# A change to a kernel

A Trainium2 kernel in raw Bass for eight cores. Each change is traced through the code before it is run; then its result is given, and at the end why.

## The inputs

From the reference program:

~~~python
D_MODEL = 1024
BATCH = 16
SEQ = 2048
DEPTH = 2
EPS = 1e-6
POOL_WINDOWS = (2, 4, 8, 16)
POOL_GROUPS = 4
POOL_DH = D_MODEL // 8
POOL_WIDTH = POOL_GROUPS * POOL_DH
CONV_WIDTH = D_MODEL // 2
CONV_K = 3
AB_IN = POOL_WIDTH + 3 * CONV_WIDTH
AB_OUT = POOL_WIDTH + CONV_WIDTH
SGU_CHUNK = 128
SGU_GROUPS = 4
SGU_DH = D_MODEL // 8
SGU_WIDTH = SGU_GROUPS * SGU_DH
SB_HEADS = 8
SB_DH = 64
SB_WIDTH = SB_HEADS * SB_DH
SB_BLOCK = 128
CD_IN = 2 * SGU_WIDTH + 3 * SB_WIDTH
CD_OUT = SGU_WIDTH + SB_WIDTH
D_FF = 4 * D_MODEL
N_AB = (DEPTH + 1) // 2
N_CD = DEPTH // 2
kernel_name = 'hybrid_pool_conv_sgu_stickbreak_trunk'
def setup_inputs(seed: int = 0) -> dict:
    key = jax.random.key(seed)
    ks = jax.random.split(key, 20)
    nrm = jax.random.normal
    f32 = jnp.float32
    res_scale = 1.0 / math.sqrt(2 * DEPTH)
    return {
        'x': nrm(ks[0], (BATCH, SEQ, D_MODEL), f32),
        'mix_norm_g': 1.0 + 0.01 * nrm(ks[1], (DEPTH, D_MODEL), f32),
        'mlp_norm_g': 1.0 + 0.01 * nrm(ks[2], (DEPTH, D_MODEL), f32),
        'ab_w_in': nrm(ks[3], (N_AB, D_MODEL, AB_IN), f32) * D_MODEL ** -0.5,
        'pool_w': nrm(ks[4], (N_AB, POOL_GROUPS, POOL_DH, POOL_DH), f32) * POOL_DH ** -0.5,
        'pool_scale': 1.0 + 0.02 * nrm(ks[5], (N_AB, POOL_GROUPS, POOL_DH), f32),
        'conv_w': nrm(ks[6], (N_AB, CONV_K, CONV_WIDTH), f32) * CONV_K ** -0.5,
        'conv_b': 0.01 * nrm(ks[7], (N_AB, CONV_WIDTH), f32),
        'ab_w_out': nrm(ks[8], (N_AB, AB_OUT, D_MODEL), f32) * AB_OUT ** -0.5 * res_scale,
        'cd_w_in': nrm(ks[9], (N_CD, D_MODEL, CD_IN), f32) * D_MODEL ** -0.5,
        'sgu_norm_g': 1.0 + 0.01 * nrm(ks[10], (N_CD, SGU_WIDTH), f32),
        'sgu_norm_b': 0.01 * nrm(ks[11], (N_CD, SGU_WIDTH), f32),
        'sgu_w': nrm(ks[12], (N_CD, SGU_GROUPS, SGU_CHUNK, SGU_CHUNK), f32) * SGU_CHUNK ** -0.5,
        'sgu_b': 1.0 + 0.01 * nrm(ks[13], (N_CD, SGU_GROUPS, SGU_CHUNK), f32),
        'cd_w_out': nrm(ks[14], (N_CD, CD_OUT, D_MODEL), f32) * CD_OUT ** -0.5 * res_scale,
        'mlp_w1': nrm(ks[15], (DEPTH, D_MODEL, D_FF), f32) * D_MODEL ** -0.5,
        'mlp_w2': nrm(ks[16], (DEPTH, D_FF, D_MODEL), f32) * D_FF ** -0.5 * res_scale,
        'final_norm_g': 1.0 + 0.01 * nrm(ks[17], (D_MODEL,), f32),
    }
~~~

## The kernel

This version passes the check below. Parts that the changes do not touch are left out, as marked.

~~~python
import contextlib
import numpy as np
import concourse.bass as bass
import concourse.mybir as mybir
from concourse.bass_utils import run_bass_kernel_spmd
F32 = mybir.dt.float32
BF16 = mybir.dt.bfloat16
AF = mybir.ActivationFunctionType
ALU = mybir.AluOpType
NCORES = 8
SEQ = 2048
D = 1024
NSEQ = 2
EPS = 1e-6
RING = 16
NEG = -30000.0
ENGS = ("pe", "act", "dve", "pool", "sp")
class LT:
    __slots__ = ("name", "w", "rs")
    def __init__(self, name):
        self.name = name
        self.w = None
        self.rs = []
class Op:
    __slots__ = ("eng", "fn", "waits", "dma", "chan", "val", "sig", "vc", "idx", "val2")
class Sched:
    def __init__(self, nc):
        self.nc = nc
        self.ops = {e: [] for e in ENGS}
        self.cur = {e: {} for e in ENGS}
        self.dma_gen = {}
    def alias(self, new_lts, old_lts):
        pend = []
        for t in old_lts:
            if t.w is not None:
                pend.append(t.w)
            pend.extend(t.rs)
        for t in new_lts:
            t.rs = list(t.rs) + pend
    def op(self, eng, fn, reads=(), writes=(), dma_key=None):
        o = Op()
        o.eng = eng
        o.fn = fn
        o.dma = dma_key is not None
        o.sig = o.dma
        o.idx = len(self.ops[eng])
        deps = []
        for t in reads:
            if t.w is not None:
                deps.append(t.w)
        for t in writes:
            if t.w is not None:
                deps.append(t.w)
            deps.extend(t.rs)
        cur = self.cur[eng]
        waits = []
        for d in deps:
            if (not d.dma) and (not o.dma) and d.eng == "pe" and eng == "pe":
                continue
            if cur.get(d.chan, -1) >= d.val:
                continue
            waits.append(d)
            d.sig = True
            for k, v in d.vc.items():
                if cur.get(k, -1) < v:
                    cur[k] = v
        best = {}
        for d in waits:
            if d.chan not in best or best[d.chan].val < d.val:
                best[d.chan] = d
        o.waits = list(best.values())
        if o.dma:
            g = self.dma_gen.get(dma_key, 0) + 1
            self.dma_gen[dma_key] = g
            o.chan = ("dma", dma_key)
            o.val = g
        else:
            o.chan = eng
            o.val = o.idx
        vc = dict(cur)
        vc[o.chan] = o.val
        o.vc = vc
        for t in reads:
            t.rs.append(o)
        for t in writes:
            t.w = o
            t.rs = []
        self.ops[eng].append(o)
        return o
    def emit(self, final_waits=()):
# ... lines 91 to 100 left out
        with contextlib.ExitStack() as st:
            esem = {e: st.enter_context(nc.semaphore("s_" + e)) for e in ENGS}
            dsem = {k: st.enter_context(nc.semaphore("d_%d" % i)) for i, k in enumerate(dma_keys)}
            block = st.enter_context(nc.Block())
            def semval(d):
                if d.dma:
                    return dsem[d.chan[1]], 16 * d.val
                return esem[d.eng], d.val2
# ... lines 109 to 125 left out
            block.tensor(run("pe"))
            block.scalar(run("act"))
            block.vector(run("dve"))
            block.gpsimd(run("pool"))
            block.sync(run("sp"))
HT = 1024
NT = 2
NS = 11
def _blk(W, col0):
    return np.ascontiguousarray(
        W[:, col0:col0 + 128].reshape(8, 128, 128).transpose(1, 0, 2)).reshape(128, 1024)
def _mov(W, col0):
    m = np.ascontiguousarray(
        W[:, col0:col0 + 512].reshape(8, 128, 512).transpose(1, 0, 2)).reshape(128, 4, 1024)
    return [np.ascontiguousarray(m[:, i]) for i in range(4)]
def _mlp_blocks(inp, l):
    w1 = inp["mlp_w1"][l]
    w2 = inp["mlp_w2"][l]
    out = []
    for q in range(4):
        for j in range(8):
            out.append(_blk(w1, (q * 8 + j) * 128))
        for c in range(8):
            out.append(_blk(w2[q * 1024:(q + 1) * 1024], c * 128))
    return out
def _prep_weights(inp):
# ... lines 152 to 168 left out
    blocks += _mov(w, 2048)
    assert len(blocks) == NB1
    w = inp["cd_w_out"][0]
    for c in range(8):
        blocks.append(_blk(w, c * 128))
    blocks += _mlp_blocks(inp, 1)
    wblk = np.ascontiguousarray(np.stack(blocks, 0)).astype(np.float32, copy=False)
    def col8(v):
        return v.reshape(8, 128).T
# ... lines 178 to 191 left out
    cf = np.concatenate([
        gv, rc.reshape(128, 64),
        np.tile(inp["sgu_norm_g"][0].reshape(1, 512), (128, 1)),
        np.tile(inp["sgu_norm_b"][0].reshape(1, 512), (128, 1)),
        np.tile(inp["sgu_b"][0].reshape(1, 512), (128, 1)),
# ... lines 197 to 204 left out
    tril = np.tile((j <= k).astype(np.float32), (1, 4))
    sg = np.concatenate([wT, tril], axis=1).astype(np.float32)
    return dict(wblk=wblk, cf=cf, cb=cb, sg=sg)
NB1 = 108
NB2 = 72
NBLK = NB1 + NB2
NCF = 1664
ZB = (0, 1, 2)
AVB = 3
NRMB = 4
NA = 4
WM = 0.4
WB = 0.6
WD2 = 112 + 32 * WB
WD1 = 32 * WM + WD2
LAG = 6
DB = (5, 6, 7)
class Builder:
    def __init__(self):
        nc = self.nc = bass.Bass("TRN2", target_bir_lowering=False)
        self.S = Sched(nc)
        self.xT = nc.dram_tensor("xT", [NSEQ, D, SEQ], F32, kind="ExternalInput").ap()
        self.wblk = nc.dram_tensor("wblk", [NBLK, 128, 1024], F32, kind="ExternalInput").ap()
        self.cf_d = nc.dram_tensor("cf", [128, NCF], F32, kind="ExternalInput").ap()
        self.cb_d = nc.dram_tensor("cb", [128, 768], F32, kind="ExternalInput").ap()
        self.sg_d = nc.dram_tensor("sg", [128, 1024], F32, kind="ExternalInput").ap()
        self.oT = nc.dram_tensor("oT", [NSEQ, D, SEQ], F32, kind="ExternalOutput").ap()
        self.hsp = nc.dram_tensor("hsp", [NSEQ, 2, 128, 8, HT], F32, kind="Internal").ap()
        self.wbf = nc.dram_tensor("wbf", [NBLK, 128, 1024], BF16, kind="Internal").ap()
        self.L_wbf = [None] * NBLK
        self.mixd = nc.dram_tensor("mixd", [NSEQ, 2, 128, 8, HT], BF16, kind="Internal").ap()
        self.off = 16512
        self.lim = 229344
        self.tick = 0
        self.seq = 0
        self.pend = []
        self.out_ops = []
        self.blk_next = 0
        self.blk_use = 0
        self.blk_done = 0
        self.copies = []
        self.bank_rr = 0
        self.ns = 0
        self.nsq = 0
        self.nms = 0
        self.nvb = 0
        self.nab = 0
        self.nacc = {}
        self.reserved = set()
        self.flip = 0
        self.seen = set()
        self._alloc()
    def sb(self, name, shape, dt, off=None):
        n = 1
        for s in shape[1:]:
            n *= s
        nbytes = n * (4 if dt == F32 else 2)
        nbytes = (nbytes + 31) // 32 * 32
        if off is None:
            off = self.off
            self.off += nbytes
            assert self.off <= self.lim, (name, self.off)
        return self.nc.alloc_sbuf_tensor_at(name, list(shape), dt, offset=off)
    def _alloc(self):
        nc = self.nc
        sb = self.sb
        self.hT = sb("hT", [128, 8, HT], F32)
        self.xn = sb("xn", [128, 8, HT], BF16)
        self.mix = sb("mix", [128, 8, HT], BF16)
        self.xnf = sb("xnf", [128, 8, HT // 2], F32, off=self.off - 32 * HT)
        self.mixf = sb("mixf", [128, 8, HT // 2], F32, off=self.off - 16 * HT)
        self.wring = sb("wring", [128, RING, 1024], BF16)
        self.kT_off = self.off
        self.kT = sb("kT", [128, 4, SEQ], BF16)
        self.V = sb("V", [128, 16, 512], BF16)
        self.qT = sb("qT", [128, 4, HT], BF16)
        self.cf = sb("cfs", [128, NCF], F32)
        self.cb = sb("cbs", [128, 768], BF16)
        self.wmt = sb("wmt", [128, 512], BF16)
        self.sq = [sb("sq%d" % i, [128, 512], F32) for i in range(2)]
        self.acc = [sb("acc%d" % i, [128, 512], F32) for i in range(2)]
        self.accb = [sb("accb%d" % i, [128, 512], BF16) for i in range(2)]
        self.st = [sb("st%d" % i, [128, 528], F32) for i in range(NS)]
        self.vb = [sb("vb%d" % i, [128, 512], BF16) for i in range(4)]
        self.st6 = sb("st6", [128, 4, 8], F32)
        self.hc = sb("hc", [128, 4, 2], F32)
        self.hp = sb("hp", [128, 4, 16], F32)
        self.R = [sb("R%d" % i, [128, 520], F32) for i in range(2)]
        self.A = [sb("A%d" % i, [128, 512], BF16) for i in range(NA)]
        self.AT = [sb("AT%d" % i, [128, 4, 512], BF16) for i in range(3)]
        self.cc = sb("cc", [128, 16], F32)
        self.one = sb("one", [128, 512], BF16)
        self.ones = self.one[:, 0:128]
        self.qp = [sb("qp%d" % i, [128, 512], BF16) for i in range(4)]
        self.sgst = sb("sgst", [128, 1024], F32, off=self.kT_off)
        self.ps = [nc.alloc_psum_tensor("ps%d" % i, [128, 1024], F32) for i in range(4)]
        self.L_bank = [LT("bank%d" % i) for i in range(8)]
        self.L_h = [[LT("h%d_%d" % (c, t)) for t in range(NT)] for c in range(8)]
        self.L_xn = [[LT("xn%d_%d" % (c, t)) for t in range(NT)] for c in range(8)]
        self.L_mix = [[LT("mix%d_%d" % (c, t)) for t in range(NT)] for c in range(8)]
        self.L_ring = [LT("ring%d" % i) for i in range(RING)]
        self.L_k = [[LT("k%d_%d" % (a, t)) for t in range(4)] for a in range(4)]
        self.L_V = [LT("V%d" % n) for n in range(16)]
        self.L_q = [[[LT("q%d%d%d" % (a, t, h)) for h in range(2)] for t in range(NT)] for a in range(4)]
        self.L_cf, self.L_cg, self.L_cb, self.L_wmt, self.L_ones = (LT(x) for x in ("cf", "cg", "cb", "wmt", "ones"))
        self.L_sq = [LT("sq%d" % i) for i in range(2)]
        self.L_acc = [LT("acc%d" % i) for i in range(2)]
        self.L_accb = [LT("accb%d" % i) for i in range(4)]
        self.L_st = [LT("st%d" % i) for i in range(NS)]
        self.L_vb = [LT("vb%d" % i) for i in range(4)]
        self.L_st6 = [LT("st6%d" % i) for i in range(4)]
        self.L_hc = [LT("hc%d" % i) for i in range(4)]
        self.L_hp = [LT("hp%d" % i) for i in range(4)]
        self.L_R = [LT("R%d" % i) for i in range(2)]
        self.L_A = [LT("A%d" % i) for i in range(NA)]
        self.L_AT = [[LT("AT%d%d" % (i, r)) for r in range(4)] for i in range(3)]
        self.L_cc = [LT("cc%d" % i) for i in range(16)]
        self.L_Rw = [LT("Rw%d" % i) for i in range(2)]
        self.L_qp = [LT("qp%d" % i) for i in range(4)]
        self.L_sgst = LT("sgst")
        self.L_hsp = [[[[LT("hsp") for t in range(NT)] for c in range(8)] for f in range(2)] for s in range(NSEQ)]
        self.L_md = [[[[LT("md") for t in range(NT)] for c in range(8)] for f in range(2)] for s in range(NSEQ)]
    def bank_ap(self, i):
        return self.ps[i // 2][:, (i % 2) * 512:(i % 2) * 512 + 512]
    def dbank(self):
        i = DB[self.bank_rr]
        self.bank_rr = (self.bank_rr + 1) % len(DB)
        return i
    def stile(self):
        while self.ns in self.reserved:
            self.ns = (self.ns + 1) % NS
        i = self.ns
        self.ns = (self.ns + 1) % NS
        return self.st[i], self.L_st[i]
    def nextab(self, more=False):
        i = self.nab
        if more and i >= 2:
            self.nab = (i + 1) % (2 + NA)
            return self.A[i - 2], self.L_A[i - 2]
        i %= 2
        self.nab = (i + 1) % (2 + NA if more else 2)
        return self.accb[i], self.L_accb[i]
    def later(self, d, fn, key=None):
        self.pend.append((self.tick + d, self.seq, key, fn))
        self.seq += 1
    def _run(self, item):
        self.pend.remove(item)
        item[3]()
    def step(self):
        self.tick += 1
        while True:
            due = [p for p in self.pend if p[0] <= self.tick]
            if not due:
                break
            self._run(min(due, key=lambda p: p[:2]))
    def need(self, key):
        while any(p[2] == key for p in self.pend):
            self._run(min(self.pend, key=lambda p: p[:2]))
    def copy_out(self, gb, b, slot):
        self.S.op("sp", lambda e: e.dma_start(out=self.wbf[b], in_=self.wring[:, slot, :]),
                  reads=[self.L_ring[slot]], writes=[self.L_wbf[b]], dma_key=("wb", slot))
    def prefetch(self, upto=None, after=()):
        while self.blk_next < min(self.blk_done + RING, len(self.blk_seq)) and (upto is None or self.blk_next < upto):
            gb = self.blk_next
            if gb == 2:
                self.S.op("pool", lambda e: e.dma_start(out=self.cb[:], in_=self.cb_d), reads=after,
                          writes=[self.L_cb], dma_key="cb")
            self.need(("cp", gb - RING))
            slot = gb % RING
            b = self.blk_seq[gb]
            L = self.L_ring[slot]
            if self.L_wbf[b] is None:
                self.S.op("pool", (lambda slot, b: (lambda e: e.dma_start(out=self.wring[:, slot, :], in_=self.wblk[b])))(slot, b),
                          reads=after, writes=[L], dma_key=("ring", slot))
                if gb >= RING and (b < NB1 or b % 2 or b in self.seen):
                    self.L_wbf[b] = LT("wbf")
                    self.copies.append((gb, b, slot))
                self.seen.add(b)
            else:
                self.S.op("sp", (lambda slot, b: (lambda e: e.dma_start(out=self.wring[:, slot, :], in_=self.wbf[b])))(slot, b),
                          reads=[self.L_wbf[b]], writes=[L], dma_key=("hring", slot))
            self.blk_next += 1
    def take(self, n):
        self.prefetch()
        gb = self.blk_use
        self.blk_use += n
        assert self.blk_use <= self.blk_next
        for i, x in enumerate([x for x in self.copies if x[0] < self.blk_use]):
            self.copies.remove(x)
            self.later(2 + i, (lambda x: (lambda: self.copy_out(*x)))(x), ("cp", x[0]))
        return [(gb + i) % RING for i in range(n)]
    def release(self, n=1):
        self.blk_done += n
        self.prefetch()
    def group(self, pairs, evac):
        bi = self.dbank()
        ap = self.bank_ap(bi)
        n = len(pairs)
        for i, (l, r, lts) in enumerate(pairs):
            self.S.op("pe", (lambda l, r, i: (lambda pe: pe.matmul(ap, lhsT=l, rhs=r, start=(i == 0), stop=(i == n - 1))))(l, r, i),
                      reads=lts, writes=[self.L_bank[bi]])
        evac(ap, self.L_bank[bi])
        self.step()
    def wgroup(self, slot, rhs, L_rhs, t, evac, order=range(8)):
        ts = slice(t * 512, (t + 1) * 512)
        self.group([(self.wring[:, slot, k * 128:(k + 1) * 128], rhs[:, k, ts], [self.L_ring[slot], L_rhs[k][t]])
                    for k in order], evac)
    def tgroup(self, slot0, n, evac):
        ns = slice(n * 128, (n + 1) * 128)
        self.group([(self.xn[:, k, ns], self.wring[:, slot0 + k // 2, (k % 2) * 512:(k % 2) * 512 + 512],
                     [self.L_ring[slot0 + k // 2], self.L_xn[k][n // 4]]) for k in range(8)], evac)
    def setup(self):
        S = self.S
        S.op("dve", lambda e: e.memset(self.one[:], 1.0), writes=[self.L_ones])
        for t in range(NT):
            for c in range(8):
                self.load_x(0, 0, c, t, t, ("sp", "act")[c % 2])
                if t == 0 and c == 1:
                    S.op("sp", lambda e: e.dma_start(out=self.cf[:, 0:128], in_=self.cf_d[:, 0:128]),
                         writes=[self.L_cf], dma_key="cf")
        for gb in range(RING):
            self.prefetch(gb + 1, [self.L_h[(1, 3, 5, 6, 7)[min(gb, 4)]][1]])
        S.op("sp", lambda e: e.dma_start(out=self.sgst[:], in_=self.sg_d), reads=[self.L_ring[5]],
             writes=[self.L_sgst], dma_key="sgst")
        S.op("sp", lambda e: e.dma_start(out=self.cf[:, 128:NCF], in_=self.cf_d[:, 128:NCF]),
             writes=[self.L_cg], dma_key="cg")
        S.alias([x for r in self.L_k for x in r], [self.L_sgst])
# ... lines 432 to 434 left out
    def setup_late(self):
        S = self.S
        S.op("pool", lambda e: e.tensor_tensor(out=self.wmt[:], in0=self.sgst[:, 0:512], in1=self.sgst[:, 512:1024],
                                               op=ALU.mult),
             reads=[self.L_sgst], writes=[self.L_wmt])
        S.alias([x for r in self.L_k for x in r], [self.L_sgst])
    def ph(self, t):
        return t ^ self.flip
    def load_x(self, s, f, c, t, p, eng="sp", after=()):
        tok = f * HT + t * 512
        self.S.op(eng, lambda e: e.dma_start(
            out=self.hT[:, c, p * 512:(p + 1) * 512], in_=self.xT[s, c * 128:(c + 1) * 128, tok:tok + 512]),
                  reads=after, writes=[self.L_h[c][p]], dma_key=("h", c, p))
    def load_h(self, s, f, c, t, p):
        ts = slice(t * 512, (t + 1) * 512)
        self.S.op("sp", lambda e: e.dma_start(out=self.hT[:, c, p * 512:(p + 1) * 512], in_=self.hsp[s, f, :, c, ts]),
                  reads=[self.L_hsp[s][f][c][t]], writes=[self.L_h[c][p]], dma_key=("h", c, p))
    def spill_h(self, s, f, c, t):
        p = self.ph(t)
        ts = slice(t * 512, (t + 1) * 512)
        self.S.op("sp", lambda e: e.dma_start(out=self.hsp[s, f, :, c, ts], in_=self.hT[:, c, p * 512:(p + 1) * 512]),
                  reads=[self.L_h[c][p]], writes=[self.L_hsp[s][f][c][t]], dma_key=("hs", c, t))
    def load_mix(self, s, f, t, dst=None, L_dst=None):
        ts = slice(t * 512, (t + 1) * 512)
        dst, L_dst = (self.mix, self.L_mix) if dst is None else (dst, L_dst)
        self.S.op("sp", lambda e: e.dma_start(out=dst[:, :, ts], in_=self.mixd[s, f, :, :, ts]),
                  reads=[self.L_md[s][f][c][t] for c in range(8)],
                  writes=[L_dst[c][t] for c in range(8)], dma_key=("mx", t))
    def load_next(self, nxt, c, t, p):
        if nxt is None:
            return
        kind, s, f = nxt
        if kind == 1:
            self.load_x(s, f, c, t, p)
        else:
            self.load_h(s, f, c, t, p)
    def norm_chunk(self, c, t, gcol, d=1, final=None, on_pe=False, src=None, lag=3, rate=2):
        S = self.S
# ... lines 473 to 476 left out
        def h_in(k):
            if src is not None:
                return src[k][0][:, 0:512], src[k][1]
            return self.hT[:, k, p * 512:(p + 1) * 512], self.L_h[k][p]
        def square():
# ... lines 482 to 492 left out
            hin, L_hin = h_in(c)
            S.op("act", lambda e: e.activation(out=out[:], in_=hin, func=AF.Square), reads=[L_hin], writes=[L_out])
            if on_pe:
                self.later(1, lambda: last(st, out, L_out, c == 0, c == 7), key)
            elif c > 0:
                a, L_a = self.acc[st], self.L_acc[st]
                res, L_res = (a, L_a) if c < 7 else self.nextab()
                S.op("pool", lambda e: e.tensor_tensor(out=res[:], in0=a[:], in1=out[:], op=ALU.add),
                     reads=[L_a, L_out], writes=[L_res])
                if c == 7:
                    self.later(lag, lambda: last(NRMB, res, L_res, True, True), key)
        def last(bi, ab, L_ab, start, stop):
            nb = self.bank_ap(bi)
# ... lines 506 to 510 left out
            L_nb = self.L_bank[bi]
            S.op("act", lambda e: e.activation(out=nb, in_=nb, func=AF.Ln, scale=1.0 / D, bias=self.cf[:, 60:61]),
                 reads=[L_nb, self.L_cf], writes=[L_nb])
            S.op("act", lambda e: e.activation(out=nb, in_=nb, func=AF.Exp, scale=-0.5), reads=[L_nb], writes=[L_nb])
            for k in range(8):
                self.later(1 + k // rate, (lambda k: (lambda: apply(k, nb, L_nb)))(k), key)
        def apply(k, ms, L_ms):
            g = self.cf[:, gcol + k:gcol + k + 1]
            hin, L_hin = h_in(k)
            rd = [L_hin, L_ms, self.L_cf]
            if final is None:
                S.op("dve", lambda e: e.scalar_tensor_tensor(
                    out=self.xn[:, k, ts], in0=hin, scalar=g, in1=ms, op0=ALU.mult, op1=ALU.mult),
                     reads=rd, writes=[self.L_xn[k][t]])
                if src is not None and k == 7:
                    self.reserved.clear()
                return
            s, f, nxt = final
            tok = f * HT + t * 512
            dst = self.oT[s, k * 128:(k + 1) * 128, tok:tok + 512]
            if t == 1 and nxt is not None and nxt[0] == 1:
                buf, L = (self.xnf, self.L_xn) if k < 4 else (self.mixf, self.L_mix)
                m = 2 * (k % 4)
# ... lines 534 to 547 left out
        else:
            self.later(d, square, key)
    def add_h(self, c, t):
        p = self.ph(t)
        h = self.hT[:, c, p * 512:(p + 1) * 512]
        def evac(ap, L):
            self.S.op("dve", lambda e: e.tensor_tensor(out=h, in0=ap, in1=h, op=ALU.add),
                      reads=[L, self.L_h[c][p]], writes=[self.L_h[c][p]])
        return evac
    def back(self, norm=None, before=None, order=range(8), src=None):
        slots = self.take(8)
        rhs, L_rhs = (self.mix, self.L_mix) if src is None else src
        for t in range(NT):
            if before is not None:
                before(t)
            for c in range(8):
                self.wgroup(slots[c], rhs, L_rhs, t, self.add_h(c, t), order)
                if norm is not None:
                    norm(c, t)
                if t == NT - 1:
                    self.release()
                yield 1 if norm is None else WB
    def mlp(self, gcol, norm, before_last=None, after_up=None):
        S = self.S
        for q in range(4):
            slots = self.take(8)
            if q == 3 and before_last is not None:
                before_last()
            for t in range(NT):
                self.need(("xn", t))
                ts = slice(t * 512, (t + 1) * 512)
                for j in range(8):
                    def evac(ap, L, j=j, t=t, ts=ts):
                        r, L_r = self.stile()
                        S.op("act", lambda e: e.activation(out=r[:, 0:512], in_=ap, func=AF.Relu),
                             reads=[L], writes=[L_r])
                        if j % 2:
                            S.op("dve", lambda e: e.tensor_tensor(out=self.mix[:, j, ts], in0=r[:, 0:512],
                                                                  in1=r[:, 0:512], op=ALU.mult),
                                 reads=[L_r], writes=[self.L_mix[j][t]])
                        else:
                            S.op("act", lambda e: e.activation(out=self.mix[:, j, ts], in_=r[:, 0:512], func=AF.Square),
                                 reads=[L_r], writes=[self.L_mix[j][t]])
                    self.wgroup(slots[j], self.xn, self.L_xn, t, evac)
                    if t == NT - 1:
                        self.release()
                    if q == 3 and j == 7 and after_up is not None:
                        after_up(t)
                    yield 1
            last = q == 3
            yield from self.back(norm if last else None)
    def mixer0(self, s, f, first):
        S = self.S
# ... lines 601 to 605 left out
        if True:
            if True:
                for t, i in order:
                    self.need(("xn", t))
                    ts = slice(t * 512, (t + 1) * 512)
                    head = f == 0 and t == 0
                    sl = slots[4 * i:4 * i + 4]
                    xb, L_xb = self.stile()
# ... lines 614 to 621 left out
                    if head:
                        S.op("pool", (lambda u: (lambda e: e.memset(u[:, 0:2], 0.0)))(u), writes=[L_u])
                        S.op("pool", (lambda a: (lambda e: e.memset(a[:, 0:16], 0.0)))(a), writes=[L_a])
                    else:
                        S.op("pool", (lambda u, i: (lambda e: e.tensor_copy(out=u[:, 0:2], in_=self.hc[:, i, :])))(u, i),
                             reads=[self.L_hc[i]], writes=[L_u])
                        S.op("pool", (lambda a, g: (lambda e: e.tensor_copy(out=a[:, 0:16], in_=self.hp[:, g, :])))(a, g),
                             reads=[self.L_hp[g]], writes=[L_a])
                    def ev_xb(ap, L, xb=xb, L_xb=L_xb):
                        S.op("act", lambda e: e.activation(out=xb[:, 0:512], in_=ap, func=AF.Copy),
                             reads=[L], writes=[L_xb])
                    def ev_gc(ap, L, xb=xb, L_xb=L_xb, u=u, L_u=L_u, y=y, L_y=L_y, i=i, w0=w0, w1=w1, w2=w2, bb=bb):
                        S.op("dve", lambda e: e.tensor_tensor(out=u[:, 2:514], in0=ap, in1=xb[:, 0:512], op=ALU.mult),
                             reads=[L, L_xb], writes=[L_u])
                        S.op("dve", lambda e: e.tensor_scalar(out=y[:, 0:512], in0=u[:, 2:514], scalar1=w2, scalar2=bb,
                                                              op0=ALU.mult, op1=ALU.add),
                             reads=[L_u, self.L_cf], writes=[L_y])
                        S.op("dve", lambda e: e.scalar_tensor_tensor(out=y[:, 0:512], in0=u[:, 1:513], scalar=w1,
                                                                     in1=y[:, 0:512], op0=ALU.mult, op1=ALU.add),
                             reads=[L_u, L_y, self.L_cf], writes=[L_y])
                        S.op("dve", lambda e: e.scalar_tensor_tensor(out=y[:, 0:512], in0=u[:, 0:512], scalar=w0,
                                                                     in1=y[:, 0:512], op0=ALU.mult, op1=ALU.add),
                             reads=[L_u, L_y, self.L_cf], writes=[L_y])
                        S.op("pool", lambda e: e.tensor_copy(out=self.hc[:, i, :], in_=u[:, 512:514]),
                             reads=[L_u], writes=[self.L_hc[i]])
                    def ev_a(ap, L, a=a, L_a=L_a, s1=s1, L_s1=L_s1, s2=s2, L_s2=L_s2, g=g, head=head, t=t, ts=ts):
                        S.op("act", lambda e: e.activation(out=a[:, 16:528], in_=ap, func=AF.Copy),
                             reads=[L], writes=[L_a])
                        src, L_src, d, lo = a, L_a, 1, 0
                        for k in range(g + 1):
                            dst, L_dst = ((s1, L_s1), (s2, L_s2))[k % 2]
                            lo += d
                            S.op("pool", (lambda src, dst, d, lo: (lambda e: e.tensor_tensor(
                                out=dst[:, lo:528], in0=src[:, lo:528], in1=src[:, lo - d:528 - d], op=ALU.add)))(src, dst, d, lo),
                                 reads=[L_src], writes=[L_dst])
                            src, L_src = dst, L_dst
                            d *= 2
                        S.op("pool", lambda e: e.tensor_copy(out=self.hp[:, g, :], in_=a[:, 512:528]),
                             reads=[L_a], writes=[self.L_hp[g]])
                        tmp, L_tmp = (s2, L_s2) if src is s1 else (s1, L_s1)
# ... lines 662 to 665 left out
                        def pooled():
# ... lines 667 to 670 left out
                            S.op("dve", lambda e: e.scalar_tensor_tensor(
                                out=pb[:, :], in0=src[:, 16:528], scalar=1.0 / wdw, in1=a[:, 16:528],
                                op0=ALU.mult, op1=ALU.subtract),
                                 reads=[L_src, L_a], writes=[L_pb])
                            if head:
                                S.op("dve", lambda e: e.tensor_tensor(out=pb[:, 0:16], in0=tmp[:, 0:16], in1=a[:, 16:32],
                                                                      op=ALU.subtract),
                                     reads=[L_tmp, L_a], writes=[L_pb])
                        def poolmm():
                            bi = self.dbank()
                            bap = self.bank_ap(bi)
                            S.op("pe", lambda pe: pe.matmul(bap, lhsT=self.cb[:, 256 + g * 128:384 + g * 128], rhs=pb[:, :],
                                                            start=True, stop=True),
                                 reads=[self.L_cb, L_pb], writes=[self.L_bank[bi]])
                            S.op("act", lambda e: e.activation(out=self.mix[:, g, ts], in_=bap, func=AF.Copy,
                                                               scale=cf[:, 40 + g:41 + g]),
                                 reads=[self.L_bank[bi], self.L_cf], writes=[self.L_mix[g][t]])
                        self.later(3, pooled, ("m0", t))
                        self.later(8, poolmm, ("m0", t))
                    def ev_gb(ap, L, y=y, L_y=L_y, i=i, t=t, ts=ts):
                        S.op("dve", lambda e: e.tensor_tensor(out=self.mix[:, 4 + i, ts], in0=ap, in1=y[:, 0:512],
                                                              op=ALU.mult),
                             reads=[L, L_y], writes=[self.L_mix[4 + i][t]])
                    for slot, ev in zip(sl, (ev_xb, ev_gc, ev_a, ev_gb)):
                        self.wgroup(slot, self.xn, self.L_xn, t, ev)
                        if t == NT - 1:
                            self.release()
                        yield WM
    def d1a(self, s, f, normed):
        if not normed:
            for t in range(NT):
                for c in range(8):
                    self.norm_chunk(c, t, 0, c, on_pe=True)
                self.need(("xn", t))
            self.later(24, self.setup_late)
        self.need(("xs", 0))
        yield from self.mixer0(s, f, not normed)
        yield from self.back(lambda c, t: self.norm_chunk(c, t, 8, int(c < 7)), before=lambda t: self.need(("m0", t)),
                             order=(4, 3, 5, 2, 6, 1, 7, 0))
        def fin(c, t):
            self.norm_chunk(c, t, 16, int(c < 7))
            self.spill_h(s, f, c, t)
        yield from self.mlp(8, fin)
    def p1(self, s, f, nxt):
        S = self.S
        cf = self.cf
        gbc, bbc, bsb = cf[:, 128:640], cf[:, 640:1152], cf[:, 1152:1664]
        def sgu_b(n, vt, L_vt, vnb, L_vnb):
            t = n // 4
            ns = slice(n * 128, (n + 1) * 128)
            bj = self.dbank()
            bap = self.bank_ap(bj)
            def fn(pe):
                ins = None
                for g in range(4):
                    ins = pe.matmul(bap[:, g * 128:(g + 1) * 128], lhsT=vnb[:, g * 128:(g + 1) * 128],
                                    rhs=self.wmt[:, g * 128:(g + 1) * 128], start=True, stop=True,
                                    skip_group_check=True)
                return ins
            S.op("pe", fn, reads=[L_vnb, self.L_wmt], writes=[self.L_bank[bj]])
            S.op("dve", lambda e: e.tensor_tensor(out=vt[:, 0:512], in0=bap, in1=bsb, op=ALU.add),
                 reads=[self.L_bank[bj], self.L_cg], writes=[L_vt])
            S.op("dve", lambda e: e.tensor_tensor(
                out=self.mix[:, 0:4, ns], in0=vt[:, 0:512].rearrange("p (g t) -> p g t", g=4), in1=self.mix[:, 0:4, ns],
                op=ALU.mult),
                 reads=[L_vt] + [self.L_mix[g][t] for g in range(4)],
                 writes=[self.L_mix[g][t] for g in range(4)])
            if n % 4 == 3:
                ts = slice(t * 512, (t + 1) * 512)
                S.op("sp", lambda e: e.dma_start(out=self.mixd[s, f, :, 0:4, ts], in_=self.mix[:, 0:4, ts]),
                     reads=[self.L_mix[g][t] for g in range(4)], writes=[self.L_md[s][f][g][t] for g in range(4)],
                     dma_key=("cs", t))
                if t == 0 and nxt[0] == 2:
                    self.load_mix(nxt[1], nxt[2], 0)
        def ev_v(ap, L, n):
# ... lines 746 to 749 left out
            st6, L_st6 = self.st6, self.L_st6[vi]
            S.op("act", lambda e: e.activation(out=vt[:, 0:512], in_=ap, func=AF.Gelu),
                 reads=[L], writes=[L_vt])
            S.op("dve", lambda e: e.bn_stats(out=st6[:, vi, 0:6], in_=vt[:, 0:512]), reads=[L_vt], writes=[L_st6])
            S.op("dve", lambda e: e.bn_aggr(out=st6[:, vi, 6:8], in_=st6[:, vi, 0:6]), reads=[L_st6], writes=[L_st6])
            S.op("dve", lambda e: e.tensor_scalar(out=st6[:, vi, 7:8], in0=st6[:, vi, 7:8], scalar1=EPS,
                                                  scalar2=None, op0=ALU.add), reads=[L_st6], writes=[L_st6])
            S.op("pool", lambda e: e.tensor_tensor(out=st6[:, vi, 7:8], in0=st6[:, vi, 7:8], in1=cf[:, 61:62],
                                                   op=ALU.pow), reads=[L_st6, self.L_cf], writes=[L_st6])
            def norm2():
                S.op("dve", lambda e: e.tensor_scalar(out=vt[:, 0:512], in0=vt[:, 0:512], scalar1=st6[:, vi, 6:7],
                                                      scalar2=st6[:, vi, 7:8], op0=ALU.subtract, op1=ALU.mult),
                     reads=[L_vt, L_st6], writes=[L_vt])
                S.op("pool", lambda e: e.tensor_tensor(out=vt[:, 0:512], in0=vt[:, 0:512], in1=gbc, op=ALU.mult),
                     reads=[L_vt, self.L_cg], writes=[L_vt])
                S.op("pool", lambda e: e.tensor_tensor(out=vnb[:], in0=vt[:, 0:512], in1=bbc, op=ALU.add),
                     reads=[L_vt, self.L_cg], writes=[L_vnb])
            self.later(2, norm2, "sgu")
            self.later(8, lambda: sgu_b(n, vt, L_vt, vnb, L_vnb), "sgu")
        def ev_u(ap, L, g, t):
            S.op("act", lambda e: e.activation(out=self.mix[:, g, t * 512:(t + 1) * 512], in_=ap, func=AF.Gelu),
                 reads=[L], writes=[self.L_mix[g][t]])
        def ev_q(ap, L, a, t):
            S.op("act", lambda e: e.activation(out=self.qT[:, a, t * 512:(t + 1) * 512], in_=ap, func=AF.Copy, scale=0.125),
                 reads=[L], writes=self.L_q[a][t])
        def ev_k(ap, L, a, t):
            tq = 2 * f + t
            S.op("act", lambda e: e.activation(out=self.kT[:, a, tq * 512:(tq + 1) * 512], in_=ap, func=AF.Copy),
                 reads=[L], writes=[self.L_k[a][tq]])
        def ev_V(ap, L, n):
            S.op("act", lambda e: e.activation(out=self.V[:, 8 * f + n, :], in_=ap, func=AF.Copy),
                 reads=[L], writes=[self.L_V[8 * f + n]])
        def run(slot, ev, j, t):
            self.wgroup(slot, self.xn, self.L_xn, t, lambda ap, L: ev(ap, L, j, t))
# ... lines 784 to 805 left out
        for t in range(NT):
# ... lines 807 to 809 left out
            for a in range(4):
# ... lines 811 to 815 left out
                self.tgroup(slots[4], n, lambda ap, L: ev_V(ap, L, n))
                if t == 0 and a == 3:
                    self.need("sgu")
                    if nxt[0] == 2:
# ... lines 820 to 822 left out
    def d2(self, s, f, nxt, src=None):
        S = self.S
        yield from self.back(lambda c, t: self.norm_chunk(c, t, 24, int(c < 7)), src=src)
        def fin(c, t):
            if nxt is None and t == 1:
                self.norm_chunk(c, t, 32, int(c < 7), final=(s, f, nxt), on_pe=True)
            else:
                self.norm_chunk(c, t, 32, int(c < 7), final=(s, f, nxt), lag=2 if t else 3)
        def after_up(t):
            if nxt is not None and nxt[0] == 2:
                self.load_mix(nxt[1], nxt[2], t, self.xn, self.L_xn)
        def stage():
# ... lines 835 to 844 left out
            for c in range(8):
                self.norm_chunk(c, 0, 0, 7 + c, src=src, lag=3, rate=1)
        yield from self.mlp(24, fin, stage if nxt is not None and nxt[0] == 1 else None, after_up)
        if nxt is None:
            self.need(("xn", 0))
# ... lines 850 to 854 left out
    def attention(self, s, f):
        S = self.S
# ... lines 857 to 860 left out
        N = len(items)
        def info(n):
            t, a, kc, h, r = items[n]
            Tq = 2 * f + t
            pi = (4 * t + a) % 2
            diag = kc == Tq
            return t, Tq, a, kc, h, r, diag, (r + 1) * 128 if diag else 512, pi * 2 + h, pi * 8 + h * 4 + r
        def load_q(n):
            t, Tq, a, kc, h, r, diag, w, qi, j = info(n)
            ts = slice(t * 512, (t + 1) * 512)
            hp = slice(h * 64, (h + 1) * 64)
            if diag and r == 0:
                S.op("dve", lambda e: e.tensor_copy(out=self.qp[qi][hp, :], in_=self.qT[hp, a, ts]),
                     reads=[self.L_q[a][t][h]], writes=[self.L_qp[qi]])
                S.op("pool", lambda e: e.memset(self.cc[:, j:j + 4], 1.0), writes=self.L_cc[j:j + 4])
        def st1(n):
            t, Tq, a, kc, h, r, diag, w, qi, j = info(n)
            zb = ZB[n % 3]
            zp = self.bank_ap(zb)
            def zmm(pe):
                ins = pe.matmul(zp[:, 0:w], lhsT=self.qp[qi][:, r * 128:(r + 1) * 128],
                                rhs=self.kT[:, a, kc * 512:kc * 512 + w],
                                start=True, stop=not diag, skip_group_check=True)
                if diag:
                    ins = pe.matmul(zp[:, w - 128:w], lhsT=ident, rhs=negm, start=False, stop=True,
                                    skip_group_check=True)
                return ins
            S.op("pe", zmm, reads=[self.L_k[a][kc], self.L_qp[qi], self.L_cb], writes=[self.L_bank[zb]])
            S.op("act", lambda e: e.activation(out=zp[:, 0:w], in_=zp[:, 0:w], func=AF.Sigmoid, scale=-1.0),
                 reads=[self.L_bank[zb]], writes=[self.L_bank[zb]])
        def st2(n):
            t, Tq, a, kc, h, r, diag, w, qi, j = info(n)
            zb = ZB[n % 3]
            zp = self.bank_ap(zb)
            R, L_R = self.R[n % 2], self.L_R[n % 2]
            S.op("dve", lambda e: e.tensor_tensor_scan(
                out=R[:, 0:w][:, ::-1], data0=zp[:, 0:w][:, ::-1], data1=self.one[:, 0:w],
                initial=self.cc[:, j:j + 1], op0=ALU.mult, op1=ALU.min),
                 reads=[self.L_bank[zb], self.L_cc[j], self.L_ones], writes=[L_R])
            S.op("act", lambda e: e.activation(out=R[:, w:w + 1], in_=self.cc[:, j:j + 1], func=AF.Copy),
                 reads=[self.L_cc[j]], writes=[self.L_Rw[n % 2]])
        def st3(n):
            t, Tq, a, kc, h, r, diag, w, qi, j = info(n)
            R, L_R = self.R[n % 2], self.L_R[n % 2]
            A, L_A = self.A[n % NA], self.L_A[n % NA]
            if kc > 0:
                S.op("pool", lambda e: e.tensor_copy(out=self.cc[:, j:j + 1], in_=R[:, 0:1]),
                     reads=[L_R], writes=[self.L_cc[j]])
            S.op("pool", lambda e: e.tensor_tensor(out=A[:, 0:w], in0=R[:, 1:w + 1], in1=R[:, 0:w], op=ALU.subtract),
                 reads=[L_R, self.L_Rw[n % 2]], writes=[L_A])
            ai = (n // 4) % 3
            nb = w // 128
            S.op("sp", lambda e: e.dma_start_transpose(
                out=self.AT[ai][:, 0:nb, r * 128:(r + 1) * 128], in_=A[:, 0:w]),
                 reads=[L_A], writes=[self.L_AT[ai][r]], dma_key=("at", ai, r))
        def st4(n):
            t, Tq, a, kc, h, r, diag, w, qi, j = info(n)
            if h == 0 or r < 3:
                return
            ts = slice(t * 512, (t + 1) * 512)
            avp = self.bank_ap(AVB)
            ai = ((n // 4 - 1) % 3, (n // 4) % 3)
            def avmm(pe):
                ins = None
                for b in range(4):
                    c0 = b * 128 if diag else 0
                    for i in range(2):
                        ins = pe.matmul(avp[i * 64:(i + 1) * 64, c0:512],
                                        lhsT=self.V[:, kc * 4 + b, a * 128 + i * 64:a * 128 + (i + 1) * 64],
                                        rhs=self.AT[ai[i]][:, b, c0:512], start=diag and b == 0,
                                        stop=kc == 0 and b == 3, skip_group_check=True)
                return ins
            S.op("pe", avmm, reads=[self.L_V[kc * 4 + b] for b in range(4)] + self.L_AT[ai[0]] + self.L_AT[ai[1]],
                 writes=[self.L_bank[AVB]])
            if kc == 0:
                S.op("act", lambda e: e.activation(out=self.qT[:, a, ts], in_=avp[:, :], func=AF.Copy),
                     reads=[self.L_bank[AVB]], writes=self.L_q[a][t])
                S.op("sp", lambda e: e.dma_start(out=self.mixd[s, f, :, 4 + a, ts], in_=self.qT[:, a, ts]),
                     reads=self.L_q[a][t], writes=[self.L_md[s][f][4 + a][t]], dma_key=("ds", a, t))
        def pre():
            load_q(0)
            load_q(1)
        def slot(n):
            if n + 2 < N:
                load_q(n + 2)
            if 0 <= n - LAG < N:
                st4(n - LAG)
            if 0 <= n - 2 < N:
                st3(n - 2)
            if 0 <= n - 1 < N:
                st2(n - 1)
            if n < N:
                st1(n)
        return N + LAG, slot, pre
    def build(self):
        segs = [(1, 0, 0), (1, 0, 1), (2, 0, 0), (1, 1, 0), (1, 1, 1), (2, 0, 1), (2, 1, 0), (2, 1, 1)]
        self.blk_seq = []
        for kind, s, f in segs:
            self.blk_seq += list(range(NB1)) if kind == 1 else list(range(NB1, NBLK))
        nxt = dict(zip(segs, segs[1:] + [None]))
        self.setup()
        def window(gens, total, att, part=0.97):
            n, done, k = 0, 0, 0
            if att is not None:
                n, slot, pre = self.attention(*att)
                pre()
            for gen in gens:
                for w in gen:
                    done += w
                    while k < n and k < n * done / (part * total):
                        slot(k)
                        k += 1
            assert k == n, (k, n, done)
        A, B = 0, 1
        window([self.d1a(A, 0, False), self.p1(A, 0, nxt[(1, A, 0)])], 1, None)
        window([self.d1a(A, 1, True)], WD1, (A, 0))
        window([self.p1(A, 1, nxt[(1, A, 1)])], 1, None)
        window([self.d2(A, 0, nxt[(2, A, 0)]), self.d1a(B, 0, True)], WD1 + WD2, (A, 1))
        window([self.p1(B, 0, nxt[(1, B, 0)])], 1, None)
        window([self.d1a(B, 1, True)], WD1, (B, 0))
        window([self.p1(B, 1, nxt[(1, B, 1)])], 1, None)
        window([self.d2(A, 1, nxt[(2, A, 1)]), self.d2(B, 0, nxt[(2, B, 0)], (self.xn, self.L_xn))], 2 * WD2, (B, 1), 0.9)
        window([self.d2(B, 1, None, (self.xn, self.L_xn))], 1, None)
        assert self.blk_use == len(self.blk_seq)
        self.S.emit(final_waits=self.out_ops)
        return self.nc
_CACHE = {}
# ... lines 988 to 1005 left out
~~~

## The check

Each version is built for the chip and then run in the instruction-level simulator with its race detector on. The run must end, and the outputs must be finite and agree with the reference within bounds. A version can fail by a data race, a semaphore race, a deadlock, NaN or inf, wrong values, a read of memory that it has not written, or a refusal by the build. The simulator fills memory that was never written with NaN and refuses most reads of bytes that still belong to an earlier tile.

## Change 1, to the kernel above

~~~diff
--- before.py
+++ after.py
@@ -232,6 +232,7 @@
         self.hsp = nc.dram_tensor("hsp", [NSEQ, 2, 128, 8, HT], F32, kind="Internal").ap()
         self.wbf = nc.dram_tensor("wbf", [NBLK, 128, 1024], BF16, kind="Internal").ap()
         self.L_wbf = [None] * NBLK
+        self.L_cast = [LT("cast%d" % i) for i in range(8)]
         self.mixd = nc.dram_tensor("mixd", [NSEQ, 2, 128, 8, HT], BF16, kind="Internal").ap()
         self.off = 16512
         self.lim = 229344
@@ -252,7 +253,6 @@
         self.nacc = {}
         self.reserved = set()
         self.flip = 0
-        self.seen = set()
         self._alloc()
     def sb(self, name, shape, dt, off=None):
         n = 1
@@ -319,7 +319,7 @@
         self.L_A = [LT("A%d" % i) for i in range(NA)]
         self.L_AT = [[LT("AT%d%d" % (i, r)) for r in range(4)] for i in range(3)]
         self.L_cc = [LT("cc%d" % i) for i in range(16)]
-        self.L_Rw = [LT("Rw%d" % i) for i in range(2)]
+        self.L_Ac = [LT("Ac%d" % i) for i in range(NA)]
         self.L_qp = [LT("qp%d" % i) for i in range(4)]
         self.L_sgst = LT("sgst")
         self.L_hsp = [[[[LT("hsp") for t in range(NT)] for c in range(8)] for f in range(2)] for s in range(NSEQ)]
@@ -363,6 +363,10 @@
     def copy_out(self, gb, b, slot):
         self.S.op("sp", lambda e: e.dma_start(out=self.wbf[b], in_=self.wring[:, slot, :]),
                   reads=[self.L_ring[slot]], writes=[self.L_wbf[b]], dma_key=("wb", slot))
+    def cast_out(self, b):
+        self.L_wbf[b] = LT("wbf")
+        self.S.op("pool", lambda e: e.dma_start(out=self.wbf[b], in_=self.wblk[b]), writes=[self.L_wbf[b], self.L_cast[b % 8]],
+                  dma_key=("cast", b % 8))
     def prefetch(self, upto=None, after=()):
         while self.blk_next < min(self.blk_done + RING, len(self.blk_seq)) and (upto is None or self.blk_next < upto):
             gb = self.blk_next
@@ -376,10 +380,9 @@
             if self.L_wbf[b] is None:
                 self.S.op("pool", (lambda slot, b: (lambda e: e.dma_start(out=self.wring[:, slot, :], in_=self.wblk[b])))(slot, b),
                           reads=after, writes=[L], dma_key=("ring", slot))
-                if gb >= RING and (b < NB1 or b % 2 or b in self.seen):
+                if gb >= RING:
                     self.L_wbf[b] = LT("wbf")
                     self.copies.append((gb, b, slot))
-                self.seen.add(b)
             else:
                 self.S.op("sp", (lambda slot, b: (lambda e: e.dma_start(out=self.wring[:, slot, :], in_=self.wbf[b])))(slot, b),
                           reads=[self.L_wbf[b]], writes=[L], dma_key=("hring", slot))
@@ -703,6 +706,9 @@
                     self.norm_chunk(c, t, 0, c, on_pe=True)
                 self.need(("xn", t))
             self.later(24, self.setup_late)
+        if (s, f) == (0, 1):
+            for i in range(NB2):
+                self.later(32 + 2 * i, (lambda b: (lambda: self.cast_out(b)))(NB1 + i))
         self.need(("xs", 0))
         yield from self.mixer0(s, f, not normed)
         yield from self.back(lambda c, t: self.norm_chunk(c, t, 8, int(c < 7)), before=lambda t: self.need(("m0", t)),
@@ -897,22 +903,24 @@
                 out=R[:, 0:w][:, ::-1], data0=zp[:, 0:w][:, ::-1], data1=self.one[:, 0:w],
                 initial=self.cc[:, j:j + 1], op0=ALU.mult, op1=ALU.min),
                  reads=[self.L_bank[zb], self.L_cc[j], self.L_ones], writes=[L_R])
-            S.op("act", lambda e: e.activation(out=R[:, w:w + 1], in_=self.cc[:, j:j + 1], func=AF.Copy),
-                 reads=[self.L_cc[j]], writes=[self.L_Rw[n % 2]])
         def st3(n):
             t, Tq, a, kc, h, r, diag, w, qi, j = info(n)
             R, L_R = self.R[n % 2], self.L_R[n % 2]
             A, L_A = self.A[n % NA], self.L_A[n % NA]
+            L_Ac = self.L_Ac[n % NA]
+            S.op("pool", lambda e: e.tensor_tensor(out=A[:, 0:w - 1], in0=R[:, 1:w], in1=R[:, 0:w - 1], op=ALU.subtract),
+                 reads=[L_R], writes=[L_A])
+            S.op("act", lambda e: e.activation(out=A[:, w - 1:w], in_=R[:, w - 1:w], func=AF.Identity, scale=-1.0,
+                                               bias=self.cc[:, j:j + 1]),
+                 reads=[L_R, self.L_cc[j]], writes=[L_Ac])
             if kc > 0:
-                S.op("pool", lambda e: e.tensor_copy(out=self.cc[:, j:j + 1], in_=R[:, 0:1]),
+                S.op("act", lambda e: e.activation(out=self.cc[:, j:j + 1], in_=R[:, 0:1], func=AF.Copy),
                      reads=[L_R], writes=[self.L_cc[j]])
-            S.op("pool", lambda e: e.tensor_tensor(out=A[:, 0:w], in0=R[:, 1:w + 1], in1=R[:, 0:w], op=ALU.subtract),
-                 reads=[L_R, self.L_Rw[n % 2]], writes=[L_A])
             ai = (n // 4) % 3
             nb = w // 128
             S.op("sp", lambda e: e.dma_start_transpose(
                 out=self.AT[ai][:, 0:nb, r * 128:(r + 1) * 128], in_=A[:, 0:w]),
-                 reads=[L_A], writes=[self.L_AT[ai][r]], dma_key=("at", ai, r))
+                 reads=[L_A, L_Ac], writes=[self.L_AT[ai][r]], dma_key=("at", ai, r))
         def st4(n):
             t, Tq, a, kc, h, r, diag, w, qi, j = info(n)
             if h == 0 or r < 3:
@@ -945,12 +953,12 @@
                 load_q(n + 2)
             if 0 <= n - LAG < N:
                 st4(n - LAG)
+            if n < N:
+                st1(n)
             if 0 <= n - 2 < N:
                 st3(n - 2)
             if 0 <= n - 1 < N:
                 st2(n - 1)
-            if n < N:
-                st1(n)
         return N + LAG, slot, pre
     def build(self):
         segs = [(1, 0, 0), (1, 0, 1), (2, 0, 0), (1, 1, 0), (1, 1, 1), (2, 0, 1), (2, 1, 0), (2, 1, 1)]
~~~

### Trace

1. Hunks in order.
 - `L_cast`: eight trackers. `self.seen` goes.
 - `L_Rw` goes; `L_Ac` (four trackers) arrives.
 - `cast_out(b)`: Pool DMA `wblk[b]` (fp32 DRAM) to `wbf[b]` (bf16 DRAM), key `("cast", b % 8)`.
 - `prefetch`: copy-back condition becomes `gb >= RING`.
 - `d1a`: for (0,1), 72 delayed `cast_out` calls, blocks 108..179.
 - `st2`: the ScalarE write of `R[:, w]` goes.
 - `st3`: Pool subtract covers columns 0..w-2; ScalarE Identity makes column w-1; the `cc` update moves to ScalarE; the transpose also reads `L_Ac`.
 - `slot`: `st1(n)` now precedes `st3(n-2)` and `st2(n-1)`.

2. Is any removed name still used? Printed uses of `seen` and `L_Rw` are all deleted. Unprinted lines of `attention` and others cannot be searched. No printed evidence of a leftover exists.

3. Does `cast_out` set `L_wbf[b]` before `prefetch` asks for blocks 108+? In segment order, block 108 is first at gb = 216. `prefetch` stops below `blk_done + 16`, so it needs `blk_done` ≥ 201. `d1a` consumes 16 (mixer0) + 8 (back) + 4·16 (mlp) = 88 blocks; at the end of the second one `blk_done` = 108 + 88 = 196, so `blk_next` ≤ 212. The ticks of that `d1a` are 32 + 16 + 4·32 = 176, taking mixer0's partly unprinted order as 2×4 items, which matches the 32 in `WD1 = 32 * WM + WD2`. The casts fall at ticks 32, 34, ..., 32 + 2·71 = 174. All 72 are therefore recorded before `p1` pushes `prefetch` to 216. `need` can only run them earlier, never later.

4. How does the reader order itself? At gb = 216 `L_wbf[108]` is not None, so SP issues the load with `reads=[self.L_wbf[b]]`; its dependency is the cast DMA, at semaphore value `16 * d.val`. Full-count waiting is what the Trainium skill gives as the meaning of "all data landed" in the DMA page. The write under `L_wbf[b]` and the read use the same tracker. No `copy_out` targets these blocks, since the copy branch needs `L_wbf[b] is None` at prefetch time.

5. Can two casts share a semaphore in flight? Blocks 108 and 116 both use key 108 % 8 = 4. Both write `L_cast[4]`; the second depends on the first as a DMA, and the skip in `op` needs both non-DMA PE. So 116 waits for 16 before it issues, 124 for 32, up to generation 9. Each semaphore holds a single outstanding DMA.

6. Is the cast legal? fp32 to bf16 conversion issued from GpSimd is the engine the Trainium skill assigns to casting DMAs. Shape is [128,1024] on both sides. Keys added: 8. The visible ones are rings 3·16, h and hs 32, at 12, ds 8 and a few more, plus outputs: under the 256 on the core, of which some are reserved.

7. Does the changed copy condition alter blocks below 108? The old test was already true for b < NB1 with gb ≥ 16. Blocks 0..15 at gb 0..15 are skipped, then copied at gb 108..123. Identical; only blocks 108+ differed, and these are now cast.

8. Is the last column of A the same value? Formerly `R[w]` held `cc[j]` and A[w-1] = R[w] − R[w-1]. Now Identity with scale −1 and bias `cc[:, j:j+1]` gives cc − R[w-1]. Columns 0..w-2 are R[1..w-1] − R[0..w-2], shapes 127 at w=128 and 511 at w=512. The transpose reads 0:w, all of it written. The bias is an fp32 [128,1] operand, legal for ScalarE; the output is a bf16 SBUF column at an even byte address.

9. Is `cc[j]` still the old carry then? In `st3(n)` Identity is recorded before the copy into `cc`, and the copy writes `L_cc[j]`, whose readers include Identity (ScalarE) and the scan (DVE). Same-engine ScalarE dependencies get a semaphore wait too, since only PE–PE is skipped. The j recurs at n+8 (two h by four r), so `st2(n+8)` in slot n+9 follows `st3(n)` in slot n+2 and waits on the copy. First trip: memset 1.0 by `load_q` precedes under `L_cc`. At kc = 0 no copy occurs; reuse of the same pi comes two a's on, at least 16 items later, and its memset waits for recorded readers.

10. Could ScalarE and Pool collide in A? Slot n % 4 recurs at n+4. Pool's write waits for readers of `L_A`, Identity for those of `L_Ac`; the transpose DMA is in both and itself waited for both writers. That covers w changing from 128 to 512, where Pool overwrites ScalarE's old column 127. Within one item the columns are disjoint.

11. What of `nextab(more=True)`, which hands out `A` under `L_A` alone? Its use in `norm_chunk` is unprinted. The value there is read by the matmul in `last`, and a ScalarE activation then reads that matmul's bank, so ScalarE already waited for that PE read before any later Identity. In the other direction, a write under `L_A` waits for the transpose, hence for Identity. Both directions are ordered through named waits.

12. Removing `L_Rw`: column R[w] has no remaining reader. R reuse: `st2(n+2)` writes `L_R` in slot n+3, after `st3(n)` in slot n+2 recorded the Pool and both ScalarE reads. All are waited for.

13. Does moving `st1(n)` up break a bank? It writes bank n % 3; the previous scan reader `st2(n-3)` was recorded in slot n−2, so the matmul waits for it. `st1(n)`'s sigmoid is recorded before `st2(n)` in slot n+1. Tail: `st1` stops at n = N−1, and `st3(N-1)` at slot N+1 lies below N+LAG. PE order is unchanged, st4 then st1.

14. Deadlock? Every wait points at an operation recorded earlier, and each engine emits in recorded order as far as the printed lines show, so no cycle can form. Pool's cast waits on an older DMA that needs nothing later.

15. Nothing found reaches a failure. The riskiest new access is ScalarE's write of `A[:, w-1:w]` under its own tracker; `reads=[L_A, L_Ac]` on the transpose closes it. Next is the cast timing, with 174 ticks inside 176 and still four blocks of margin. The forecast is a pass, with residual doubt in unprinted lines.

Verdict before the run: it passes the check (chance of passing: 88 in 100).

### Result

The version passed the check.

## Why change 1 passed

A near version failed with a semaphore race:

~~~text
SemaphoreRace: SP (I-33600) waits for semaphore $198 d_93 >= 16, which can be met by Pool (I-29887) (incremented it to 16) and also by Pool (I-30280) (incremented it to 288): on hardware the wait may pass after either.
~~~

From that version to this one:

~~~diff
--- before.py
+++ after.py
@@ -233,4 +233,5 @@
         self.wbf = nc.dram_tensor("wbf", [NBLK, 128, 1024], BF16, kind="Internal").ap()
         self.L_wbf = [None] * NBLK
+        self.L_cast = [LT("cast%d" % i) for i in range(8)]
         self.mixd = nc.dram_tensor("mixd", [NSEQ, 2, 128, 8, HT], BF16, kind="Internal").ap()
         self.off = 16512
@@ -365,6 +366,6 @@
     def cast_out(self, b):
         self.L_wbf[b] = LT("wbf")
-        self.S.op("pool", lambda e: e.dma_start(out=self.wbf[b], in_=self.wblk[b]), writes=[self.L_wbf[b]],
-                  dma_key=("cast", b % 4))
+        self.S.op("pool", lambda e: e.dma_start(out=self.wbf[b], in_=self.wblk[b]), writes=[self.L_wbf[b], self.L_cast[b % 8]],
+                  dma_key=("cast", b % 8))
     def prefetch(self, upto=None, after=()):
         while self.blk_next < min(self.blk_done + RING, len(self.blk_seq)) and (upto is None or self.blk_next < upto):
~~~

The easiest place to break was the semaphore behind each cast. All 72 casts go out on Pool, and an SP load of `wbf[b]` waits for `16 * d.val` on the key of its cast.

The near version listed only `writes=[self.L_wbf[b]]` and used `dma_key=("cast", b % 4)`. Each block has its own `L_wbf`, so no cast waited for another, while 18 casts counted on each key: 18 × 16 = 288. The message shows this on `d_93`: SP's wait for 16 could be met by the increment to 16 or by the one to 288.

This version adds `self.L_cast[b % 8]` to the writes and uses the same residue as the key. `op` makes each cast depend on the previous writer of that tracker; a DMA is outside the PE–PE skip. So block 116 issues after block 108 has brought its semaphore to 16, and so on through nine casts to 144. One cast per semaphore is outstanding, so each value has one meaning.

The rule is in the message. The Trainium skill's DMA page gives the chip's side: with two DMAs in flight on one semaphore, the later one's early engine increments can fill the earlier one's count. The simulator's pass covers no chip run; on a chip this is not run.

The trace in hindsight. Step 5 decided it: it asks whether two casts can be in flight on one semaphore, and closes that with `L_cast[b % 8]`. Its values recount: 108 % 8 = 4, waits of 16 and 32, nine generations.



Step 11 rests on left-out lines of `norm_chunk`, where the buffer is chosen, so its ordering of `A` against ScalarE is a guess. Step 9's recurrence at n+8 rests on the item order left out of `attention`, and step 3's 176 ticks partly on mixer0's `order`.

For the simulated schedule, the result settles the doubts over leftover names, the moved `st1` and the split column of `A`.

To carry over. When a change adds DMAs that share a completion semaphore by a key such as `b % 8`, check that each DMA, before it issues, waits for the previous one on that key or is ordered after the waits for the earlier counts; a separate tracker per destination block does not give that order.
